# A change to a kernel

A Trainium2 kernel in raw Bass. Each change is traced through the code before it is run; then its result is given, and at the end why.

## The inputs

From the reference program:

~~~python
D_MODEL = 1024
BATCH = 1
SEQ = 512
DEPTH = 1
MIX_WIDTH = D_MODEL
CONV_WIDTH = MIX_WIDTH // 2
CONV_GROUPS = 8
CONV_K = 3
HGRN_WIDTH = MIX_WIDTH - CONV_WIDTH
HGRN_HEAD_DIM = 128
HGRN_HEADS = HGRN_WIDTH // HGRN_HEAD_DIM
CHUNK = 64
IN_COLS = 3 * CONV_WIDTH + 4 * HGRN_WIDTH
N_MEM = 256
MEM_HEADS = 4
MEM_HEAD_DIM = D_MODEL // MEM_HEADS
PEER_HEADS = 8
PEER_N_KEYS = 128
PEER_N_EXPERTS = PEER_N_KEYS * PEER_N_KEYS
PEER_DK = 128
PEER_TOPK = 16
PEER_BLOCK = 128
EPS = 1e-6
kernel_name = "hymba_conv_hgrn2_memxattn_peer"
_drawn_inputs = setup_inputs
def setup_inputs(seed: int = 0) -> dict:
    key = jax.random.key(seed)
    ks = jax.random.split(key, 24)
    f32 = jnp.float32
    L, D = DEPTH, D_MODEL
    def nrm(k, shape, scale):
        return jax.random.normal(k, shape, f32) * scale
    def gain(k, shape):
        return 1.0 + 0.02 * jax.random.normal(k, shape, f32)
    return {
        "x": jax.random.normal(ks[0], (BATCH, SEQ, D), f32),
        "mem": jax.random.normal(ks[1], (BATCH, N_MEM, D), f32),
        "mix_norm_w": gain(ks[2], (L, D)),
        "w_in": nrm(ks[3], (L, D, IN_COLS), D ** -0.5),
        "conv_w": nrm(ks[4], (L, CONV_K, CONV_WIDTH), CONV_K ** -0.5),
        "conv_norm_w": gain(ks[5], (L, CONV_WIDTH)),
        "hgrn_lb_logits": 0.1 * jax.random.normal(ks[6], (L + 1, HGRN_WIDTH), f32),
        "hgrn_norm_w": gain(ks[7], (L, HGRN_WIDTH)),
        "w_out": nrm(ks[8], (L, MIX_WIDTH, D), MIX_WIDTH ** -0.5),
        "xattn_norm_w": gain(ks[9], (L, D)),
        "mem_norm_w": gain(ks[10], (L, D)),
        "wq_mem": nrm(ks[11], (L, D, D), D ** -0.5),
        "wkv_mem": nrm(ks[12], (L, D, 2 * D), D ** -0.5),
        "wo_mem": nrm(ks[13], (L, D, D), D ** -0.5),
        "ffn_norm_w": gain(ks[14], (L, D)),
        "peer_w_query": nrm(ks[15], (L, D, PEER_HEADS * 2 * PEER_DK), D ** -0.5),
        "peer_sub_keys": nrm(ks[16], (L, PEER_HEADS, 2, PEER_N_KEYS, PEER_DK), PEER_DK ** -0.5),
        "peer_down": nrm(ks[17], (L, PEER_N_EXPERTS, D), D ** -0.5),
        "peer_up": nrm(ks[18], (L, PEER_N_EXPERTS, D), 0.5),
        "final_norm_w": gain(ks[19], (D,)),
    }
def setup_inputs(seed=0):
    import zlib
    import numpy as np
    out = dict(_drawn_inputs(seed))
    spreads = {}
    factors = {'hgrn_lb_logits': 4.178,
     'hgrn_norm_w': 3.102,
     'xattn_norm_w': 6.272,
     'mem_norm_w': 5.1,
     'final_norm_w': 8.062,
     'ffn_norm_w': 7.712}
    for name, (base, spread) in spreads.items():
        noise = np.random.default_rng([zlib.crc32(name.encode()), seed]).standard_normal(out[name].shape)
        drawn = base * np.exp(spread * noise) if base else spread * noise
        out[name] = __import__('jax').numpy.asarray(drawn.astype(out[name].dtype))
    for name, factor in factors.items():
        out[name] = (out[name] * factor).astype(out[name].dtype)
    return out
~~~

## The kernel

This version passes the check below. Parts that the changes do not touch are left out, as marked.

~~~python
from contextlib import ExitStack
import concourse.bass as bass
from concourse import mybir
F32 = mybir.dt.float32
F32R = mybir.dt.float32r
U32 = mybir.dt.uint32
ALU = mybir.AluOpType
ACT = mybir.ActivationFunctionType
AX_X = mybir.AxisListType.X
P = 128
D = 1024
KC = D // P
SEQ = 512
NT = SEQ // P
# ... lines 15 to 19 left out
CH = 64
NCH = SEQ // CH
MH = 4
DH = D // MH
PH = 8
NK = 128
TK = 16
# ... lines 27 to 29 left out
FRONT = 84
RAW0, RAW = 68, 16
USED = FRONT + RAW
ST = NT - 1
DT = NT - 1
DN = DT * P
TILES_LAST = (ST, 0, 1, 2)
EXP_AT = (16, 36, 56)
TURN_AT = (20, 40, 60)
# ... lines 39 to 45 stand in the diff
DCH = DN // CH
# ... lines 47 to 59 stand in the diff
    ctx = ExitStack()
    with ctx:
        def sem(name):
            return ctx.enter_context(nc.semaphore(name))
        KB = 256
        with ExitStack() as over:
            def aliased(name, kb, shape, now):
                if kb > now:
                    over.enter_context(nc.sbuf_tensor(f"pad{kb}", [P, (kb - now) * KB], F32))
                return over.enter_context(nc.sbuf_tensor(name, [P] + shape, F32R))
            w_low = aliased("w_low", 28, [RING, D], 0)
            w_hi = aliased("w_high", 44, [RING, D], 44)
            hT_half = [aliased("hT_high", 60, [KC, SEQ], 60), aliased("hT_low", 76, [KC, SEQ], 76)]
            up_lo = aliased("up_low", 92, [4, D], 92)
            up_hi = aliased("up_high", 140, [4, D], 108)
# ... lines 75 to 83 stand in the diff
        psum = ctx.enter_context(nc.psum_tensor("psum", [P, 8, 512], F32))
        def at(kb, n, *dims):
            where, kb = (kept, kb) if kb < 44 else (arena, kb - 60)
            a = where[:, int(kb * KB):int(kb * KB) + n]
            if len(dims) == 2:
                return a.rearrange("p (a b) -> p a b", a=dims[0])
            if len(dims) == 3:
                return a.rearrange("p (a b c) -> p a b c", a=dims[0], b=dims[1])
            return a
# ... lines 93 to 108 left out
        ring = at(28, RING * D, RING, D)
# ... lines 110 to 121 left out
        S = at(92, HH * NCH * P, HH, NCH, P)
# ... lines 123 to 127 left out
        qpT = at(108, 16 * DN, 16, DN)
        qpT_s = at(132, 16 * P, 16, P)
        hT_s = at(200, KC * P, KC, P)
        score = at(140, NT * 16 * NK, NT, 16 * NK)
        keysT = at(172, 16 * NK, 16, NK)
        class TopK:
            def __init__(self, lists, small):
                self.cand = at(lists, PH * TK * TK, PH, TK * TK)
                self.onehot = at(lists + 8, PH * TK * TK, PH, TK * TK)
                self.top = at(small, 16 * TK, 16, TK)
                self.topi = at(small + 1, 16 * TK, 16, TK)
                self.best = at(small + 3, PH * TK, PH, TK)
                self.pos = at(small + 3.5, PH * TK, PH, TK)
# ... lines 141 to 154 stand in the diff
        rows_a = [at(184 + 4 * j, D) for j in range(RING_A)]
        rows_b = [at(116 + 4 * j, D) for j in range(RING_B)]
        rows_c = [at(28 + 4 * j, D) if j < 4 else at(60 + 4 * j, D) for j in range(RING_C)]
        h_row = psum[:, 6:8, :].rearrange("p a b -> p (a b)")
# ... lines 159 to 165 stand in the diff
        hidr = at(196, 4 * DN, 4, DN)
        ld_mem, ld_vec, ld_fin, ld_keys = (sem(n) for n in ("ld_mem", "ld_vec", "ld_fin", "ld_keys"))
        ld_x = [sem(f"ld_x{t}") for t in range(NT)]
        wt = [sem(f"weight_slot{s}") for s in range(RING)]
        block_used = sem("block_used")
        high_ready = sem("high_ready")
        low_ready = sem("low_ready")
        ld_ffn, h_row_ready, idx_ready = sem("ld_ffn"), sem("h_row_ready"), sem("idx_ready")
        ld_a = [sem(f"ld_down_rows_a{j}") for j in range(RING_A)]
        ld_b = [sem(f"ld_down_rows_b{j}") for j in range(RING_B)]
        ld_c = [sem(f"ld_up_rows{j}") for j in range(RING_C)]
        dot_done, gel3_ready, sparse_added = sem("dot_done"), sem("gel3_ready"), sem("sparse_added")
        up_high, up_low = sem("up_high"), sem("up_low")
        consts = sem("consts")
        class Norm:
            def __init__(self, name, src, dst, hT, tiles, gain, col, banks):
                self.src, self.dst, self.hT, self.tiles, self.gain, self.col, self.banks = src, dst, hT, tiles, gain, col, banks
                self.root, self.h, self.tr, self.high, self.ready = (
                    sem(f"{name}_{s}") for s in ("root", "h", "transposed", "high", "ready"))
# ... lines 185 to 191 left out
        bank_free = sem("bank_free")
        i_out, k_out, v_out = sem("i_out"), sem("k_out"), sem("v_out")
        i_done, v_done = sem("i_done"), sem("v_done")
        lb_diff, lb_exp = sem("lb_diff"), sem("lb_exp")
        fg_ready, logf_ready, G_ready, expG_ready, qk_ready = (
            sem(n) for n in ("fg_ready", "logf_ready", "G_ready", "expG_ready", "qk_ready"))
        conv_y, conv_sq, conv_sum, conv_root = (sem(n) for n in ("conv_y", "conv_sq", "conv_sum", "conv_root"))
        a_zero = sem("a_zero")
        ke_tr, ke_out, a_done, a_ready = (sem(n) for n in ("ke_tr", "ke_out", "a_done", "a_ready"))
        u_done, s_ready, o_done, o_sq, o_sum, o_root = (
            sem(n) for n in ("u_done", "s_ready", "o_done", "o_sq", "o_sum", "o_root"))
        mix_done, x_mixed = sem("mix_done"), sem("x_mixed")
        q_out, sc_done, sc_max, sc_exp, p_ready, p_tr, pT_out, ao_done, ao_out = (
            sem(n) for n in ("q_out", "sc_done", "sc_max", "sc_exp", "p_ready", "p_tr", "pT_out", "ao_done", "ao_out"))
        att_done, x_att = sem("att_done"), sem("x_att")
        qp_out, pk_done, pk_out = sem("qp_out"), sem("pk_done"), sem("pk_out")
# ... lines 208 to 214 stand in the diff
        ld_hid = [sem(f"ld_hid{s}") for s in range(4)]
        hid_stored = [sem(f"hid_stored{s}") for s in range(2)]
        gelu_out, w_raw, w_high, w_ready, up_done, out_done, x_added = (
            sem(n) for n in ("gelu_out", "w_raw", "w_high", "w_ready", "up_done", "out_done", "x_added"))
        ao_high, y_ready = sem("ao_high"), sem("y_ready")
        fin_root, fin_y, out_stored = (sem(n) for n in ("fin_root", "fin_y", "out_stored"))
        dve_step, act_step, pool_step = sem("dve_step"), sem("act_step"), sem("pool_step")
# ... lines 222 to 234 left out
        def _(sp):
            def load_block(b, s):
                sp.dma_start(ring[:, s, :], front_w[bass.ds(b, 1)].rearrange("b p n -> (b p) n")).then_inc(wt[s], 16)
            def load_down(i, s):
                sp.dma_start(ring[:, s, :], down_in[bass.ds(i, 1)].rearrange("b p n -> (b p) n")).then_inc(wt[s], 16)
            for s in range(RING):
                sp.wait_ge(ld_x[1 + 2 * (s // 2)], 16)
                load_block(s, s)
            sp.dma_start(mem, mem_in.rearrange("(t p) d -> p t d", p=P)).then_inc(ld_mem, 16)
            sp.dma_start(fin_w, final_in.to_broadcast([P, D])).then_inc(ld_fin, 16)
            with sp.Fori(1, FRONT // RING) as r:
                for s in range(RING):
                    sp.wait_ge(block_used, r * RING + (s + 1 - RING))
                    load_block(r * RING + s, s)
            with sp.Fori(FRONT // RING, USED // RING) as r:
                for s in range(RING):
                    sp.wait_ge(block_used, r * RING + (s + 1 - RING))
                    load_block(r * RING + (s - RAW), s)
            with sp.Fori(0, NK // RING) as r:
                for s in range(RING):
                    sp.wait_ge(block_used, r * RING + (USED + s + 1 - RING))
                    load_down(r * RING + s, s)
            def load_up(i, s):
                sp.dma_start(uraw[:, s, :], up_in[bass.ds(i, 1)].rearrange("b p n -> (b p) n")).then_inc(ld_up[s], 16)
            def load_gates(i, s):
# ... lines 260 to 296 stand in the diff
            sp.wait_ge(out_stored, 16 * NT)
        @block.gpsimd
        def _(pool):
            step = Steps(pool, pool_step)
            nc.gpsimd.memset(eps, EPS).then_inc(consts, 1)
# ... lines 302 to 308 left out
            nc.gpsimd.affine_select(out=causal[:, CH:P], in_=causal[:, CH:P], compare_op=ALU.is_ge, fill=0.0,
                                    base=-CH, pattern=[[0, P - CH]], channel_multiplier=1).then_inc(consts, 1)
            nc.gpsimd.iota(iota, pattern=[[1, P]], base=0, channel_multiplier=0,
                           allow_small_or_imprecise_dtypes=True).then_inc(consts, 1)
            step(nc.gpsimd.memset(reset, 1.0))
            nc.gpsimd.memset(reset.rearrange("p (c t) -> p c t", t=CH)[:, :, 0:1], 0.0).then_inc(consts, 1)
            def low(b, s):
                pool.wait_ge(high_ready, b + 1)
# ... lines 317 to 323 stand in the diff
                if k < DOTS_A:
                    slot, landed, ring, ahead = k % RING_A, ld_a, rows_a, RING_A
                else:
                    slot, landed, ring, ahead = (k - DOTS_A) % RING_B, ld_b, rows_b, RING_B
                if k - ahead >= (0 if k < DOTS_A else DOTS_A):
                    pool.wait_ge(dot_done, k - ahead + 1)
                nc.gpsimd.indirect_dma_start(ring[slot], None, down_rows,
# ... lines 331 to 337 stand in the diff
                    while k < RING_A:
                        down_row(k)
                        k += 1
                while k < DOTS_A and i > FIRST_GATHER and (k - RING_A) * (AHEAD - 4 - FIRST_GATHER) < (i - FIRST_GATHER - 1) * (DOTS_A - RING_A):
                    down_row(k)
                    k += 1
            pool.wait_ge(hk_ready, DT)
            pool.wait_ge(hk_tr, DT)
            while k < DOTS_A + RING_B:
                down_row(k)
                k += 1
            for i in range(AHEAD + 2, NK):
                low(FRONT + i, i % 4)
                for _ in range(DOTS_STEP[i % PER_GROUP] if i < DURING else 2):
# ... lines 352 to 356 left out
            pool.wait_ge(block_used, USED + NK)
# ... lines 358 to 364 left out
        def _(act):
# ... lines 366 to 369 left out
            act.sem_inc(gelu_out, 2)
            act.sem_inc(gate_out, 3)
# ... lines 372 to 375 left out
            def root(u, t, n):
# ... lines 377 to 379 left out
                nc.scalar.activation(rs[:, cols], ms[:, cols], ACT.Exp, scale=-0.5).then_inc(u.root, 1)
            def norm_tiles(u, landed, count):
                for t in range(u.tiles):
                    act.wait_ge(landed[t], count[t])
# ... lines 384 to 386 left out
            def norm_high(u, chunks=range(KC)):
                for k in chunks:
                    act.wait_ge(u.tr, k + 1)
                    nc.scalar.activation(u.hT[0][:, k, 0:u.tiles * P], psum[:, u.banks[k % 4], 0:u.tiles * P], ACT.Copy,
                                         scale=vec[:, u.gain + k:u.gain + k + 1]).then_inc(u.high, 1)
            def high(b, s, landed):
                act.wait_ge(wt[s], landed)
                nc.scalar.activation(w_hi[:, s, :], ring[:, s, :], ACT.Copy).then_inc(high_ready, 1)
            def high_up(i, s, landed):
                act.wait_ge(ld_up[s], landed)
                nc.scalar.activation(up_hi[:, s, :], uraw[:, s, :], ACT.Copy).then_inc(up_high, 1)
            def weight_high(i, s):
                act.wait_ge(w_raw, i + 1)
                nc.scalar.activation(wgt_half[0][:, s, :], wraw[:, s, :], ACT.Copy).then_inc(w_high, 1)
            def ahead(b):
                act.wait_ge(block_used, b - 1)
# ... lines 403 to 413 left out
            for b in range(12):
                act.wait_ge(block_used, b + 1)
                high(b + 2, (b + 2) % 4, 16 * ((b + 2) // 4 + 1))
                function, dst = ((ACT.Sigmoid, pF), (ACT.Silu, pQ), (ACT.Silu, pG))[b // 4]
                nc.scalar.activation(dst[:, b % 4, :], psum[:, b % 4, :], function).then_inc(bank_free, 1)
# ... lines 419 to 429 left out
            nc.scalar.activation(expN, G, ACT.Exp, scale=-1.0).then_inc(expG_ready, 1)
# ... lines 431 to 434 left out
            for t in range(NT):
                nc.scalar.activation(iN[:, t, :], psum[:, 4 + t, :], ACT.Copy).then_inc(i_out, 1)
            def conv_square(c):
                act.wait_ge(conv_y, c + 1)
                nc.scalar.activation(pC[:, c, :], pV[:, c, :], ACT.Square, scale=0.5).then_inc(conv_sq, 1)
            def head_root(h):
                act.wait_ge(o_sum, h + 1)
                step(nc.scalar.activation(rinv[:, h, :], psum[:, 2 + h % 2, :], ACT.Ln, bias=eps))
                nc.scalar.activation(rinv[:, h, :], rinv[:, h, :], ACT.Exp, scale=-0.5).then_inc(o_root, 1)
            for b in range(16, 28):
                ahead(b)
                act.wait_ge(block_used, b + 1)
                nc.scalar.activation((pC, pV, pB)[(b - 16) % 3][:, (b - 16) // 3, :], psum[:, b % 2, :], ACT.Copy)\
                    .then_inc(bank_free, 1)
                if b == 19:
                    for h in range(HH):
                        act.wait_ge(ke_tr, h + 1)
                        nc.scalar.activation(keN[:, h, :], psum[:, 4 + h, :], ACT.Copy).then_inc(ke_out, 1)
# ... lines 453 to 467 left out
            def keys_out(block, b):
                ahead(block)
                act.wait_ge(block_used, block + 1)
                nc.scalar.activation(KT[:, b, :], psum[:, b % 2, 0:NM], ACT.Copy).then_inc(k_out, 1)
# ... lines 472 to 481 left out
            nc.scalar.activation(junk[:, SEQ:2 * SEQ], junk[:, 0:SEQ], ACT.Exp, scale=-0.5).then_inc(conv_root, 1)
# ... lines 483 to 502 left out
            for b in range(KC):
                act.wait_ge(block_used, 52 + b + 1)
                nc.scalar.activation(qT[:, b, :], psum[:, QB[b % 4], :], ACT.Copy).then_inc(q_out, 1)
                ahead(52 + b)
            def attention_exp(h):
                act.wait_ge(sc_max, h + 1)
                for t in range(NT):
                    bank = 2 * ((h + 1) % 2) + t // 2
                    nc.scalar.activation(prob[:, h % 2, t, :], psum[:, bank, (t % 2) * NM:(t % 2 + 1) * NM], ACT.Exp,
                                         scale=DH ** -0.5, bias=nmx[:, 4 * (h % 2) + t:4 * (h % 2) + t + 1],
                                         accum_out=den[:, 4 * (h % 2) + t:4 * (h % 2) + t + 1]).then_inc(sc_exp, 1)
            attention_exp(0)
            for h in range(MH):
                for m in range(MT):
                    act.wait_ge(p_tr, MT * h + m + 1)
                    nc.scalar.activation(pT[:, h % 2, m, :], psum[:, 4 + m, :], ACT.Copy).then_inc(pT_out, 1)
                if h + 1 < MH:
                    attention_exp(h + 1)
                for c in range(2):
                    act.wait_ge(ao_done, 2 * h + c + 1)
                    nc.scalar.activation(hT_half[0][:, 2 * h + c, :], psum[:, 6 + c, :], ACT.Copy).then_inc(ao_high, 1)
            act.dma_start(keysT, keys_in).then_inc(ld_keys, 16)
            act.dma_start(ffn_row, ffn_in.to_broadcast([P, D])).then_inc(ld_ffn, 16)
# ... lines 526 to 532 left out
            for k in range(KC):
                act.wait_ge(ffns.tr, k // 4 + 1)
                nc.scalar.activation(hT_s[:, k, :], psum[:, k // 4, k % 4 * P:(k % 4 + 1) * P], ACT.Copy,
                                     scale=vec[:, V_FFN + k:V_FFN + k + 1]).then_inc(ffns.ready, 1)
# ... lines 537 to 540 left out
            def sparse_query_out(g):
                act.wait_ge(block_used, RAW0 + 4 * g + 4)
                nc.scalar.activation(qpT_s[:, 4 * g:4 * g + 4, :], psum[:, 2 + g % 2, :].rearrange("p (a b) -> p a b", a=4),
                                     ACT.Copy).then_inc(qs_out, 1)
# ... lines 545 to 552 left out
            def query_out(j, s, landed, used):
                act.wait_ge(block_used, used - 2)
                high(None, (s + 2) % 4, landed)
                act.wait_ge(block_used, used)
                nc.scalar.activation(qpT[:, bass.ds(j, 1), :], psum[:, 4 + s:5 + s, 0:DN], ACT.Copy).then_inc(qp_out, 1)
            query_out(0, 0, 16 * (FRONT // 4 + 1), FRONT + 1)
            for g in range(4):
                act.wait_ge(ks_done, g + 1)
                nc.scalar.activation(score[:, ST, g * 512:(g + 1) * 512], psum[:, g % 3, :], ACT.Copy).then_inc(ks_out, 1)
            for s in range(1, 4):
                query_out(s, s, 16 * ((FRONT + s + 2) // 4 + 1), FRONT + s + 1)
            with act.Fori(1, 3) as r:
                for s in range(4):
                    query_out(r * 4 + s, s, r * 16 + 16 * ((FRONT + s + 2) // 4 + 1), r * 4 + (FRONT + s + 1))
            for j in range(12, 16):
                query_out(j, j % 4, 16 * ((FRONT + j + 2) // 4 + 1), FRONT + j + 1)
                if j == 13:
                    act.wait_ge(best_ready, 1)
                    nc.scalar.activation(sparse_k.ebest, sparse_k.ebest, ACT.Exp).then_inc(e_ready, 1)
            for c in range(4 * DT):
                act.wait_ge(pk_done, c + 1)
# ... lines 574 to 582 stand in the diff
                nc.scalar.activation(hid[s % 2], psum[:, 4 + s % 2, 0:DN], ACT.Gelu).then_inc(gelu_out, 1)
                act.wait_ge(gelu_out, done)
# ... lines 585 to 591 stand in the diff
                        early(r * 4 + s, s, r * 16 + 16 * ((USED + s + 2) // 4 + 1), r * 4 + (USED + s + 1),
                              r * 32 + 16 * (s // 2), r * 4 + (s + 3))
            for i in range(4):
                early_at(i)
            for n in range(DT):
                early_tiles(TURN_AT[n - 1] if n else 4, EXP_AT[n])
                act.wait_ge(best_ready, n + 2)
# ... lines 599 to 616 stand in the diff
                for m in (2 * n, 2 * n + 1):
                    act.wait_ge(gate_done, m + 1)
                    nc.scalar.activation(
                        stage[:, c % 2, :, m % 16 * 4:(m % 16 + 1) * 4],
                        psum[:, m % 3, :].rearrange("p (n i) -> p i n", n=4), ACT.Copy).then_inc(gate_out, 1)
                if k == CH // TB - 1:
# ... lines 623 to 634 stand in the diff
            nc.scalar.activation(gel3, dot3, ACT.Gelu).then_inc(gel3_ready, 1)
            high_up(3, 3, 16)
            for s in range(4):
                weight_high(s, s)
            with act.Fori(1, NK // 4) as r:
                for s in range(4):
                    act.wait_ge(up_done, r * 4 + (s - 3))
# ... lines 642 to 644 left out
            for n, t in enumerate(TILES_LAST):
# ... lines 646 to 651 left out
                nc.scalar.activation(rs[:, t:t + 1], ms[:, t:t + 1], ACT.Exp, scale=-0.5).then_inc(fin_root, 1)
        @block.vector
        def _(dve):
            step = Steps(dve, dve_step)
            def norm_rows(u):
# ... lines 657 to 661 left out
                if whole < u.tiles:
                    dve.wait_ge(u.root, 2)
                    for c in (slice(0, D // 2), slice(D // 2, D)):
                        for t in range(whole, u.tiles):
                            nc.vector.tensor_scalar(u.dst[:, t, c], u.src[:, t, c], rs[:, u.col + t:u.col + t + 1], None,
                                                    ALU.mult).then_inc(u.h, 1)
            def norm_gain(u):
                for k in range(KC):
                    dve.wait_ge(u.high, k + 1)
                    nc.vector.scalar_tensor_tensor(u.hT[1][:, k, 0:u.tiles * P], psum[:, u.banks[k % 4], 0:u.tiles * P],
                                                   vec[:, u.gain + k:u.gain + k + 1], u.hT[0][:, k, 0:u.tiles * P].bitcast(F32),
                                                   ALU.mult, ALU.subtract).then_inc(u.ready, 1)
# ... lines 674 to 679 left out
            nc.vector.tensor_tensor(lbm[:, 8:12], l1, lbm[:, 0:4], ALU.subtract).then_inc(lb_diff, 1)
# ... lines 681 to 686 left out
            for h in range(HH):
# ... lines 688 to 690 left out
                nc.vector.tensor_scalar(kk[:, h, :], pF[:, h, :], -1.0, 1.0, ALU.mult, ALU.add).then_inc(fg_ready, 1)
# ... lines 692 to 698 left out
            nc.vector.tensor_copy(gend.rearrange("p (c t) -> p c t", t=1), Gc[:, :, CH - 1:CH]).then_inc(G_ready, 1)
            dve.wait_ge(G_ready, 1)
            dve.wait_ge(expG_ready, 2)
            nc.vector.tensor_tensor(Gc, gend.rearrange("p (c t) -> p c t", t=1).to_broadcast([P, HH * NCH, CH]), Gc,
                                    ALU.subtract).then_inc(G_ready, 1)
# ... lines 704 to 707 left out
            nc.vector.tensor_tensor(G, kk, G, ALU.mult).then_inc(qk_ready, 1)
            dve.wait_ge(bank_free, 16)
            def conv(c):
# ... lines 711 to 717 left out
                nc.vector.tensor_tensor(y, y, pB[:, c, :], ALU.mult).then_inc(conv_y, 1)
# ... lines 719 to 752 left out
            dve.wait_ge(block_used, 28)
# ... lines 754 to 769 left out
            def score_max(h):
# ... lines 771 to 775 left out
                nc.vector.tensor_scalar(nmx[:, o:o + NT], mx[:, o:o + NT], -DH ** -0.5, None, ALU.mult).then_inc(sc_max, 1)
            def probabilities(h):
# ... lines 778 to 780 left out
                for t in range(NT):
                    nc.vector.tensor_scalar(prob[:, h % 2, t, :], prob[:, h % 2, t, :], rden[:, o + t:o + t + 1], None,
                                            ALU.mult).then_inc(p_ready, 1)
            def attended(h):
                for c in range(2):
                    dve.wait_ge(ao_high, 2 * h + c + 1)
                    nc.vector.tensor_tensor(hT_half[1][:, 2 * h + c, :], psum[:, 6 + c, :],
                                            hT_half[0][:, 2 * h + c, :].bitcast(F32), ALU.subtract).then_inc(ao_out, 1)
# ... lines 789 to 806 left out
            def dots(first, count):
                for k in range(first, first + count):
                    if k < DOTS_A:
                        slot, landed, ring, n = k % RING_A, ld_a, rows_a, k // RING_A
                    else:
                        slot, landed, ring, n = (k - DOTS_A) % RING_B, ld_b, rows_b, (k - DOTS_A) // RING_B
                    dve.wait_ge(landed[slot], 16 * (n + 1))
# ... lines 814 to 835 left out
            def choose(scores, u, k, between_scores, between_cand, between_hot, hk_free):
# ... lines 837 to 854 left out
                for q in range(2):
                    step.put(nc.vector.tensor_tensor(
                        u.onehot.rearrange("p h (k a) -> p (h k) a", a=TK),
                        u.posf[:, q].rearrange("p h (k b) -> p (h k) b", b=1).to_broadcast([P, PH * TK, TK]),
                        iota_ps[:, 0:TK].rearrange("p (b a) -> p b a", b=1).to_broadcast([P, PH * TK, TK]), ALU.is_equal))
                    k = dots(k, 1 if between_hot > 3 * q else 0)
                    step.end()
                    step.put(nc.vector.tensor_tensor(
                        u.onehot.rearrange("p h (k a) -> p h k a", a=TK),
                        u.onehot.rearrange("p h (k a) -> p h k a", a=TK),
                        halff[:, :, q, :].rearrange("p h (b a) -> p h b a", b=1).to_broadcast([P, PH, TK, TK]), ALU.mult))
                    k = dots(k, 1 if between_hot > 3 * q + 1 else 0)
                    step.end()
                    step.put(nc.vector.tensor_reduce(u.hk[:, q, :], u.onehot.rearrange("p h (k a) -> p (h k) a", a=TK),
                                                     AX_X, ALU.add))
                    k = dots(k, 1 if between_hot > 3 * q + 2 else 0)
                    step.end()
                return k
            def gates_of(u, dst, exps):
# ... lines 874 to 889 stand in the diff
            dve.wait_ge(pk_out, 4 * DT)
# ... lines 891 to 902 stand in the diff
                    hot[:, s, 0, :].rearrange("p (n j) -> p n j", n=TB),
                    hkT[:, 0, n * TB:(n + 1) * TB].rearrange("p (n j) -> p n j", j=1).to_broadcast([P, TB, P]),
                    iota_ps.rearrange("p (n j) -> p n j", n=1).to_broadcast([P, TB, P]),
                    ALU.is_equal)
                for j in range(n * TB, (n + 1) * TB):
                    ins = nc.vector.tensor_scalar(hot[:, s, 1, j % TB * P:(j % TB + 1) * P], iota_ps, hkT[:, 1, j:j + 1],
                                                  hkT[:, 2, j:j + 1], ALU.is_equal, ALU.mult)
                ins.then_inc(hot_ready, 1)
            for n in range(STEPS):
                if n == 0:
                    dve.wait_ge(hkT_out, DT)
                if n >= HOTS:
                    dve.wait_ge(gate_done, 2 * (n + 1 - HOTS))
                hots(n, n % HOTS)
                kd = dots(kd, DOTS_STEP[n % PER_GROUP])
            kd = dots(kd, SLOTS - kd)
            def low_up(i, s):
                dve.wait_ge(up_high, i + 1)
                nc.vector.tensor_tensor(up_lo[:, s, :], uraw[:, s, :], up_hi[:, s, :].bitcast(F32),
                                        ALU.subtract).then_inc(up_low, 1)
            def sparse_up(k, s, landed, added):
                dve.wait_ge(ld_c[s], landed)
                if added is not None:
# ... lines 926 to 954 stand in the diff
            weight_low(NK - 1, 3)
            sparse_up(NK - 1, 7, 16 * (NK // RING_C), NK - 1)
            def accumulate(o):
                dve.wait_ge(out_done, o + 1)
                xs = x[:, o // 2, (o % 2) * 512:(o % 2 + 1) * 512]
                nc.vector.tensor_tensor(xs, xs, psum[:, o, :], ALU.add).then_inc(x_added, 1)
            def final(n, t):
                dve.wait_ge(fin_root, n + 1)
                nc.vector.scalar_tensor_tensor(fin_out[:, t, :], x[:, t, :], rs[:, t:t + 1], fin_w, ALU.mult, ALU.mult)\
# ... lines 964 to 973 left out
        def _(pe):
# ... lines 975 to 996 left out
            def columns(b, s, rhs, n, bank):
# ... lines 998 to 1001 left out
                ins.then_inc(block_used, 1)
            def turned_columns(u, b, bank):
                turn_tiles(u)
                pe.wait_ge(low_ready, b + 1)
                for k in range(KC):
# ... lines 1007 to 1009 left out
                    if k == KC - 1:
                        ins.then_inc(block_used, 1)
                    if k + 4 < KC:
                        turn_chunk(u, k + 4)
            def rows(b, lhs, banks, k0, tile_done=None, order=None):
# ... lines 1015 to 1024 left out
                ins.then_inc(block_used, 1)
# ... lines 1026 to 1048 left out
            def values(b0, bank):
                for s in range(4):
                    rows(b0 + s, memT_half, range(bank, bank + MT), 2 * s)
                pe.wait_ge(block_used, b0 + 4)
# ... lines 1053 to 1064 left out
            pe.wait_ge(block_used, 16)
# ... lines 1066 to 1091 left out
            for h in range(HH):
                for t in range(NT):
                    nc.tensor.matmul(psum[:, 4 + h, t * P:(t + 1) * P], iN[:, t, h * P:(h + 1) * P],
                                     aT[:, h, t * P:(t + 1) * P], start=True, stop=False, skip_group_check=True)
                    for n in (2 * t, 2 * t + 1):
                        if n == 0:
                            continue
                        ins = nc.tensor.matmul(psum[:, 4 + h, n * CH:(n + 1) * CH], S[:, h, n, :],
                                               pQ[:, h, n * CH:(n + 1) * CH], start=False, stop=(n % 2 == 1),
                                               skip_group_check=True)
# ... lines 1102 to 1123 left out
            def product(lhs, b0, done, first, order, parts=None):
                for hf in range(2):
# ... lines 1126 to 1131 left out
                    pe.wait_ge(block_used, b0 + 4 * hf + 4)
# ... lines 1133 to 1185 left out
            for q in range(RAW):
# ... lines 1187 to 1194 left out
                ins.then_inc(block_used, 1)
# ... lines 1196 to 1214 left out
            with pe.Fori(1, 4) as r:
                for s in range(4):
                    pe.wait_ge(qp_out, r * 4 + (s - 3))
                    columns(r * 4 + (68 + s), s, hT_half, DN, 4 + s)
            pe.wait_ge(ks_out, 4)
            for c in range(4 * DT):
                g, t = c // DT, c % DT
                pe.wait_ge(qp_out, max(4 * g + 4, {4: 13, 5: 14}.get(PB[c], 0)))
                if c >= 4:
                    pe.wait_ge(pk_out, c - 1 if c >= 10 else c - 3)
                for hp in range(4 * g, 4 * g + 4):
                    ins = nc.tensor.matmul(psum[:, PB[c], hp % 4 * NK:(hp % 4 + 1) * NK], qpT[:, hp, t * P:(t + 1) * P],
                                           keysT[:, hp, :], start=True, stop=True)
                ins.then_inc(pk_done, 1)
            def first_product(i, s):
# ... lines 1230 to 1245 stand in the diff
                pe.wait_ge(w_ready, i + 1)
                for o in range(2 * DT):
                    if first and o in (4, 5):
                        pe.wait_ge(gelu_out, NK - 1 + o - 4 + 1)
                    ins = three(psum[:, o, :], [w[:, s, (o // 2) * P:(o // 2 + 1) * P] for w in wgt_half],
# ... lines 1251 to 1253 left out
                if not last:
                    ins.then_inc(up_done, 1)
            pe.wait_ge(pk_out, 8)
            for n in range(DT):
                with pe.Fori(TURN_AT[n - 1] // 4 if n else 0, TURN_AT[n] // 4) as r:
                    for s in range(4):
                        first_product(r * 4 + s, s)
# ... lines 1261 to 1267 stand in the diff
                for h in range(12):
                    first_product(r * 12 + (AHEAD + h), h % 4)
                    gate_step(r * 12 + h, h)
            with pe.Fori(DURING // 4, NK // 4) as r:
                for s in range(4):
                    first_product(r * 4 + s, s)
            pe.wait_ge(gate_out, 2 * STEPS + 3)
# ... lines 1275 to 1277 left out
            with pe.Fori(1, NK // 4 - 1) as r:
                for s in range(4):
                    second_product(r * 4 + s, s)
            for s in range(4):
                second_product(NK - 4 + s, s, last=(s == 3))
# ... lines 1283 to 1321 left out
~~~

## The check

Each version is built for the chip and then run in the instruction-level simulator with its race detector on. The run must end, and the outputs must be finite and agree with the reference within bounds. A version can fail by a data race, a semaphore race, a deadlock, NaN or inf, wrong values, a read of memory that it has not written, or a refusal by the build. The simulator fills memory that was never written with NaN and refuses most reads of bytes that still belong to an earlier tile.

## Change 1, to the kernel above

~~~diff
--- before.py
+++ after.py
@@ -39,7 +39,7 @@
 AHEAD = TURN_AT[-1]
 TB = 8
 STEPS = DN // TB
-HOTS = 2
+HOTS = 3
 PER_GROUP = 6
 GROUPS = STEPS // PER_GROUP
 DURING = AHEAD + PER_GROUP * GROUPS
@@ -47,13 +47,15 @@
 GT = 4
 SLOTS = PH * TK
 RING_A, RING_B, RING_C = 5, 4, 8
-DOTS_SCORES = ((0, 0, 2, 2), (2, 2, 2, 2), (2, 2, 2, 2))
+DOTS_SCORES = ((2, 2, 2, 2),) * 3
 DOTS_CAND = (1, 1, 1, 1)
-DOTS_HOT = (6, 6, 4)
-DOTS_A = 48
-DOTS_STEP = (1, 1, 1, 1, 1, 1)
+DOTS_HOT = (6, 6, 6)
+DOTS_A = 54
+DOTS_STEP = (2, 1, 2, 1, 2, 1)
 DOTS_B = GROUPS * sum(DOTS_STEP)
-FIRST_GATHER = 4
+FIRST_GATHER = 0
+KEEP = 16
+SPILL = NK - KEEP
 V_MIX, V_CONV, V_HGRN, V_LB0, V_LB1, V_ATT, V_MEM, V_FFN, V_CW = 0, 8, 12, 16, 20, 24, 32, 40, 48
 NV = V_CW + 3 * CC
 def build(nc, x_in, mem_in, vecs_in, final_in, ffn_in, front_w, keys_in, down_in, down_rows, up_in, out, gate_dram, hid_dram):
@@ -75,9 +77,6 @@
             wgt_half = [aliased("wgt_high", 172, [4, DN], 156), aliased("wgt_low", 180, [4, DN], 178)]
             memT_half = [aliased("memT_high", 188, [KC, NM], 186), aliased("memT_low", 196, [KC, NM], 196)]
             w_half, up_half = (w_hi, w_low), (up_hi, up_lo)
-        with ExitStack() as over:
-            over.enter_context(nc.sbuf_tensor("pad_hot", [P, 92 * KB], F32))
-            hot = over.enter_context(nc.sbuf_tensor("hot", [P, HOTS, 3, TB * P], F32R))
         kept = ctx.enter_context(nc.sbuf_tensor("kept", [P, 44 * KB], F32))
         ctx.enter_context(nc.sbuf_tensor("under_w", [P, 16 * KB], F32))
         arena = ctx.enter_context(nc.sbuf_tensor("arena", [P, 146 * KB], F32))
@@ -141,14 +140,11 @@
                 self.posd = at(small + 4, PH * TK, PH, TK)
                 self.posf = at(small + 4.5, 2 * PH * TK, 2, PH, TK)
                 self.ebest = at(small + 5.5, PH * TK, PH, TK)
-                self.hk = at(small + 6, 4 * P, 4, P)
+                self.hk = at(small + 6, 3 * P, 3, P)
         dense_k, sparse_k = TopK(108, 124), TopK(184, 92)
         hk = dense_k.hk
         esum = at(27.75, 16)
-        glow = at(100, P)
-        gden = at(100.5, P)
-        ghigh = hot[:, 1, 0, 0:P]
-        hkT = at(132, 4 * DN, 4, DN)
+        hkT = at(132, 3 * DN, 3, DN)
         hid = [at(138, DN), at(204, DN)]
         idx3, gate3, dot3, gel3, w3 = (at(23.5 + 0.5 * j, SLOTS) for j in range(5))
         ffn_row = at(180, D)
@@ -159,7 +155,9 @@
         fin_out = at(60, NT * D, NT, D)
         iota_ps = psum[:, 3, 0:P]
         topf = psum[:, 1, 0:16 * TK].rearrange("p (a b) -> p a b", a=16)
+        hot = at(92, HOTS * 2 * TB * P, HOTS, 2, TB * P)
         stage = at(140, 2 * P * CH, 2, P, CH)
+        hid_kept = [at(156 + 1.5 * j if j < 10 else 186 + 1.5 * (j - 10), DN) for j in range(KEEP)]
         uraw = at(92, 4 * D, 4, D)
         wraw = at(108, 4 * DN, 4, DN)
         gates = [at(116 + 6 * q, DCH * GT * CH, DCH, GT * CH) for q in range(4)]
@@ -208,7 +206,7 @@
         qs_out, ks_done, ks_out = sem("qs_out"), sem("ks_done"), sem("ks_out")
         best_ready, e_ready, hk_ready, hk_tr, hkT_out = (
             sem(n) for n in ("best_ready", "e_ready", "hk_ready", "hk_tr", "hkT_out"))
-        hot_ready, hot_low, gate_done, gate_out = (sem(n) for n in ("hot_ready", "hot_low", "gate_done", "gate_out"))
+        hot_ready, gate_done, gate_out = (sem(n) for n in ("hot_ready", "gate_done", "gate_out"))
         stored = [sem(f"gates_stored{s}") for s in range(2)]
         ld_up = [sem(f"ld_up{s}") for s in range(4)]
         ld_gate = [sem(f"ld_gate{s}") for s in range(4)]
@@ -260,37 +258,38 @@
                 sp.dma_start(gates[s], gate_dram[:, :, bass.ds(i * CH, GT * CH)]).then_inc(ld_gate[s], 16)
             def load_hid(i, s):
                 sp.dma_start(hidr[:, s, :], hid_dram[bass.ds(i, 1)].rearrange("b p n -> (b p) n")).then_inc(ld_hid[s], 16)
+            def block_of(u):
+                return u + SPILL if u < KEEP else u - KEEP
             sp.wait_ge(gate_done, 2 * STEPS)
-            for s in range(4):
-                load_up(s, s)
+            for u in range(4):
+                load_up(block_of(u), u)
             for s in range(2):
                 sp.wait_ge(stored[s], 16 * (DCH // 2))
             sp.wait_ge(dot_done, SLOTS)
-            load_gates(0, 0)
+            for q in range(3):
+                load_gates(block_of(q * GT), q)
+            for u in range(4, KEEP):
+                if u % 4 == 0:
+                    if u > 4:
+                        sp.wait_ge(w_raw, u - 4)
+                    load_gates(block_of(u + 2 * GT), (u // 4 + 2) % 4)
+                sp.wait_ge(up_done, u - 3)
+                load_up(block_of(u), u % 4)
             for s in range(2):
-                sp.wait_ge(hid_stored[s], 16 * 2)
-            for s in range(4):
-                load_hid(s, s)
-            load_gates(4, 1)
-            load_gates(8, 2)
-            for s in range(2):
-                sp.wait_ge(hid_stored[s], 16 * NK // 2)
-            def next_block(i, s, quad_free=None, quad=True):
+                sp.wait_ge(hid_stored[s], 16 * (SPILL // 2))
+            def next_block(u, i, s, quad=True):
                 if s % 4 == 0 and quad:
-                    if quad_free is not None:
-                        sp.wait_ge(w_raw, quad_free)
+                    sp.wait_ge(w_raw, u - 4)
                     load_gates(i + 2 * GT, (s // 4 + 2) % 4)
-                sp.wait_ge(w_raw, i - 3)
+                sp.wait_ge(w_raw, u - 3)
                 load_hid(i, s % 4)
-                sp.wait_ge(up_done, i - 3)
+                sp.wait_ge(up_done, u - 3)
                 load_up(i, s % 4)
-            for i in range(4, 16):
-                next_block(i, i, i - 4 if i > 4 else None)
-            with sp.Fori(1, NK // 16 - 1) as r:
+            with sp.Fori(0, NK // 16 - 2) as r:
                 for s in range(16):
-                    next_block(r * 16 + s, s, r * 16 + (s - 4))
-            for i in range(NK - 16, NK):
-                next_block(i, i % 16, i - 4, i + 2 * GT < NK)
+                    next_block(r * 16 + (s + 16), r * 16 + s, s)
+            for u in range(NK - 16, NK):
+                next_block(u, u - KEEP, u % 16, u + 2 * GT < NK)
             for n, t in enumerate(TILES_LAST):
                 sp.wait_ge(fin_y, n + 1)
                 sp.dma_start(out[t * P:(t + 1) * P, :], fin_out[:, t, :]).then_inc(out_stored, 16)
@@ -317,7 +316,7 @@
                 nc.gpsimd.tensor_tensor(w_low[:, s, :], ring[:, s, :], w_hi[:, s, :].bitcast(F32),
                                         ALU.subtract).then_inc(low_ready, 1)
             nc.gpsimd.memset(aT, 0.0).then_inc(a_zero, 1)
-            with pool.Fori(0, FRONT // 4 + 1) as r:
+            with pool.Fori(0, FRONT // 4) as r:
                 for s in range(4):
                     low(r * 4 + s, s)
             def down_row(k):
@@ -331,7 +330,7 @@
                                              bass.IndirectOffsetOnAxis(idx3[:, k:k + 1].bitcast(U32), 0))\
                     .then_inc(landed[slot], 16)
             k = 0
-            for i in range(4, AHEAD + 2):
+            for i in range(AHEAD + 2):
                 low(FRONT + i, i % 4)
                 if i == FIRST_GATHER:
                     pool.wait_ge(idx_ready, 1)
@@ -574,9 +573,8 @@
                 nc.scalar.activation(score[:, c % DT, c // DT * 512:(c // DT + 1) * 512], psum[:, PB[c], :], ACT.Copy)\
                     .then_inc(pk_out, 1)
             def early(i, s, landed, used, slot_free, done):
-                if landed is not None:
-                    act.wait_ge(block_used, used - 2)
-                    high(None, (s + 2) % 4, landed)
+                act.wait_ge(block_used, used - 2)
+                high(None, (s + 2) % 4, landed)
                 act.wait_ge(block_used, used)
                 if slot_free is not None:
                     act.wait_ge(hid_stored[s % 2], slot_free)
@@ -585,7 +583,7 @@
                 act.dma_start(hid_dram[bass.ds(i, 1)].rearrange("b p n -> (b p) n"), hid[s % 2])\
                     .then_inc(hid_stored[s % 2], 16)
             def early_at(i):
-                early(i, i % 4, 16 * ((USED + i + 2) // 4 + 1) if i + 2 < NK else None, USED + i + 1, 16 * (i // 2) if i > 1 else None, i + 3)
+                early(i, i % 4, 16 * ((USED + i + 2) // 4 + 1), USED + i + 1, 16 * (i // 2) if i > 1 else None, i + 3)
             def early_tiles(i0, i1):
                 with act.Fori(i0 // 4, i1 // 4) as r:
                     for s in range(4):
@@ -599,18 +597,10 @@
                 nc.scalar.activation(dense_k.ebest, dense_k.ebest, ACT.Exp).then_inc(e_ready, 1)
                 early_tiles(EXP_AT[n], TURN_AT[n])
                 act.wait_ge(hk_tr, n + 1)
-                nc.scalar.activation(hkT[:, :, n * P:(n + 1) * P], psum[:, 0, :].rearrange("p (a b) -> p a b", a=4), ACT.Copy)\
+                nc.scalar.activation(hkT[:, :, n * P:(n + 1) * P], psum[:, 0, 0:3 * P].rearrange("p (a b) -> p a b", a=3), ACT.Copy)\
                     .then_inc(hkT_out, 1)
-            def hot_lows(n, s):
-                act.wait_ge(hot_ready, n + 1)
-                for j in range(TB):
-                    ins = nc.scalar.activation(hot[:, s, 2, j * P:(j + 1) * P], hot[:, s, 1, j * P:(j + 1) * P].bitcast(F32),
-                                               ACT.Copy, scale=hkT[:, 3, n * TB + j:n * TB + j + 1])
-                ins.then_inc(hot_low, 1)
-            act.wait_ge(hkT_out, DT)
             for n in range(STEPS):
                 c, k = n // (CH // TB), n % (CH // TB)
-                hot_lows(n, n % HOTS)
                 early_at(AHEAD + n)
                 if k == 0 and c >= 2:
                     act.wait_ge(stored[c % 2], 16 * (c // 2))
@@ -623,12 +613,18 @@
                     act.wait_ge(gate_out, 2 * (n + 1) + 3)
                     act.dma_start(gate_dram[:, c, :], stage[:, c % 2].rearrange("p i n -> p (i n)"))\
                         .then_inc(stored[c % 2], 16)
-            early_tiles(DURING, NK - 4)
-            for i in range(NK - 4, NK):
-                early_at(i)
-                if i == NK - 3:
-                    for s in range(2):
-                        act.wait_ge(stored[s], 16 * (DCH // 2))
+            early_tiles(DURING, SPILL)
+            for j in range(KEEP):
+                i = SPILL + j
+                if j == 0:
+                    act.wait_ge(stored[0], 16 * (DCH // 2))
+                if j == 10:
+                    act.wait_ge(stored[1], 16 * (DCH // 2))
+                if i + 2 < NK:
+                    act.wait_ge(block_used, USED + i - 1)
+                    high(None, (i + 2) % 4, 16 * ((USED + i + 2) // 4 + 1))
+                act.wait_ge(block_used, USED + i + 1)
+                nc.scalar.activation(hid_kept[j], psum[:, 4 + i % 2, 0:DN], ACT.Gelu).then_inc(gelu_out, 1)
                 if i >= NK - 3:
                     high_up(i - NK + 3, i - NK + 3, 16)
             act.wait_ge(dot_done, SLOTS)
@@ -874,16 +870,16 @@
                 dve.wait_ge(e_ready, exps)
                 step(nc.vector.tensor_reduce(esum[:, 0:PH], u.ebest, AX_X, ALU.add))
                 step(nc.vector.reciprocal(esum[:, 8:16], esum[:, 0:8]))
-                step(nc.vector.tensor_tensor(dst.rearrange("p (h k) -> p h k", k=TK), u.ebest,
-                                             esum[:, 8:16].rearrange("p (h k) -> p h k", k=1).to_broadcast([P, PH, TK]),
-                                             ALU.mult))
+                return nc.vector.tensor_tensor(dst.rearrange("p (h k) -> p h k", k=TK), u.ebest,
+                                               esum[:, 8:16].rearrange("p (h k) -> p h k", k=1).to_broadcast([P, PH, TK]),
+                                               ALU.mult)
             dve.wait_ge(qs_out, 4)
             step(nc.vector.tensor_copy(iota_ps, iota))
             dve.wait_ge(ks_out, 4)
             choose(score[:, ST, :], sparse_k, 0, (0, 0, 0, 0), (0, 0, 0, 0), 0, 0)
             nc.vector.scalar_tensor_tensor(idx3.bitcast(U32), sparse_k.hk[:, 0, :], float(NK), sparse_k.hk[:, 1, :],
                                            ALU.mult, ALU.add).then_inc(idx_ready, 1)
-            gates_of(sparse_k, gate3, 1)
+            step(gates_of(sparse_k, gate3, 1))
             dve.wait_ge(ld_ffn, 16)
             dve.wait_ge(qp_out, 16)
             step(nc.vector.tensor_tensor(h_row, hn[:, ST, :], ffn_row, ALU.mult))
@@ -891,12 +887,7 @@
             kd = 0
             for n in range(DT):
                 kd = choose(score[:, n, :], dense_k, kd, DOTS_SCORES[n], DOTS_CAND, DOTS_HOT[n], n)
-                gates_of(dense_k, hk[:, 2, :], n + 2)
-                step(nc.vector.tensor_copy(ghigh, hk[:, 2, :]))
-                step(nc.vector.tensor_tensor(glow, hk[:, 2, :], ghigh.bitcast(F32), ALU.subtract))
-                step(nc.vector.tensor_scalar(gden, ghigh.bitcast(F32), 1e-30, None, ALU.max))
-                step(nc.vector.reciprocal(gden, gden))
-                nc.vector.tensor_tensor(hk[:, 3, :], glow, gden, ALU.mult).then_inc(hk_ready, 1)
+                gates_of(dense_k, hk[:, 2, :], n + 2).then_inc(hk_ready, 1)
             assert kd == DOTS_A
             def hots(n, s):
                 nc.vector.tensor_tensor(
@@ -926,29 +917,32 @@
                     dve.wait_ge(sparse_added, added)
                 nc.vector.scalar_tensor_tensor(x[:, ST, :], rows_c[s], w3[:, bass.ds(k, 1)], x[:, ST, :],
                                                ALU.mult, ALU.add).then_inc(sparse_added, 1)
-            def weigh(i, s, quad, gate_landed, landed):
+            def weigh(i, s, quad, gate_landed, landed, kept_hid=None):
                 dve.wait_ge(ld_gate[quad], gate_landed)
-                dve.wait_ge(ld_hid[s % 4], landed)
+                if kept_hid is None:
+                    dve.wait_ge(ld_hid[s % 4], landed)
+                else:
+                    dve.wait_ge(gelu_out, landed)
                 nc.vector.tensor_tensor(
                     wraw[:, s % 4, :].rearrange("p (c n) -> p c n", n=CH),
-                    hidr[:, s % 4, :].rearrange("p (c n) -> p c n", n=CH),
+                    (hidr[:, s % 4, :] if kept_hid is None else kept_hid).rearrange("p (c n) -> p c n", n=CH),
                     gates[quad][:, :, (s % 4) * CH:(s % 4 + 1) * CH], ALU.mult).then_inc(w_raw, 1)
             def weight_low(i, s):
                 dve.wait_ge(w_high, i + 1)
                 nc.vector.tensor_tensor(wgt_half[1][:, s, :], wraw[:, s, :], wgt_half[0][:, s, :].bitcast(F32),
                                         ALU.subtract).then_inc(w_ready, 1)
-            weigh(0, 0, 0, 16, 16)
+            weigh(0, 0, 0, 16, SPILL + 3, hid_kept[0])
             dve.wait_ge(gel3_ready, 1)
             step(nc.vector.tensor_tensor(w3, gel3, gate3, ALU.mult))
             for s in range(15):
                 low_up(s, s % 4)
-                weigh(s + 1, s + 1, (s + 1) // 4, 16, 16 * ((s + 1) // 4 + 1))
+                weigh(s + 1, s + 1, (s + 1) // 4, 16, SPILL + s + 4, hid_kept[s + 1])
                 weight_low(s, s % 4)
                 sparse_up(s, s % 8, 16 * (s // 8 + 1), s if s else None)
             with dve.Fori(1, NK // 16) as r:
                 for s in range(16):
                     low_up(r * 16 + (s - 1), (s - 1) % 4)
-                    weigh(r * 16 + s, s, s // 4, r * 16 + 16, r * 64 + 16 * (s // 4 + 1))
+                    weigh(r * 16 + s, s, s // 4, r * 16 + 16, r * 64 + (16 * (s // 4 + 1) - 64))
                     weight_low(r * 16 + (s - 1), (s - 1) % 4)
                     sparse_up(r * 16 + (s - 1), (s - 1) % 8, r * 32 + 16 * ((s - 1) // 8 + 1), r * 16 + (s - 1))
             low_up(NK - 1, 3)
@@ -1230,16 +1224,13 @@
                 pe.wait_ge(gelu_out, i + 1)
                 columns(i + FRONT, s, hT_half, DN, 4 + s % 2)
             def gate_step(n, h):
-                pe.wait_ge(hot_low, n + 1)
+                pe.wait_ge(hot_ready, n + 1)
                 for m in range(2):
                     pe.wait_ge(gate_out, n * 2 + (m + 1))
                     for j in range(4 * m, 4 * m + 4):
-                        gate = psum[:, (2 * h + m) % 3, j % 4 * P:(j % 4 + 1) * P]
-                        nc.tensor.matmul(gate, hot[:, h % HOTS, 1, j * P:(j + 1) * P], hot[:, h % HOTS, 0, j * P:(j + 1) * P],
-                                         start=True, stop=False, skip_group_check=True)
-                        ins = nc.tensor.matmul(gate, hot[:, h % HOTS, 2, j * P:(j + 1) * P],
-                                               hot[:, h % HOTS, 0, j * P:(j + 1) * P], start=False, stop=True,
-                                               skip_group_check=True)
+                        ins = nc.tensor.matmul(psum[:, (2 * h + m) % 3, j % 4 * P:(j % 4 + 1) * P],
+                                               hot[:, h % HOTS, 1, j * P:(j + 1) * P], hot[:, h % HOTS, 0, j * P:(j + 1) * P],
+                                               start=True, stop=True)
                     ins.then_inc(gate_done, 1)
             def second_product(i, s, first=False, last=False):
                 pe.wait_ge(up_low, i + 1)
@@ -1261,7 +1252,7 @@
                 pe.wait_ge(hk_ready, n + 1)
                 if n:
                     pe.wait_ge(hkT_out, n)
-                for j in range(4):
+                for j in range(3):
                     ins = nc.tensor.transpose(psum[:, 0, j * P:(j + 1) * P], hk[:, j, :], ident)
                 ins.then_inc(hk_tr, 1)
             with pe.Fori(0, STEPS // 12) as r:
~~~

### Trace

**1. The diff, hunk by hunk.**
- Constants: HOTS 3, DOTS_* raised, DOTS_A 54, DOTS_STEP alternating 2 and 1, FIRST_GATHER 0, KEEP 16, SPILL 112.
- `hot` moves from an F32R alias to `at(92, ...)` in F32 with two planes. `hk`/`hkT` drop to three planes; `glow`, `gden`, `ghigh` go.
- `hid_kept`: 16 buffers at 156 and at 186. `hot_low` goes.
- SP: new block order `block_of`; gates, up and hid loads are regrouped, and the `hid_stored` waits move.
- Pool: the first loop is one trip shorter and `down_row` starts at i = 0.
- Act: `early` always calls `high`; `hkT` copies three planes; `hot_lows` goes; the last 16 gelus go to `hid_kept`.
- DVE: `gates_of` returns its last instruction; `weigh` may read `hid_kept` on `gelu_out`.
- PE: one matmul per gate, three transposes.

**2. Space map, in KiB.** DN = 384, so one hid row is 1.5.
- `hot`: 3·2·1024 floats = 24, at 92..116. `hkT`: 4.5, at 132..136.5.
- `stage`: 64, at 140..204, slots split at 172. `hid_kept`: 156..171 and 186..195.
- `gates[q]`: 6·256 floats = 6 each, so 116, 122, 128, and `gates[3]` = 134..140.
- `hid[0]` = 138..139.5, `hid[1]` = 204..205.5. `hidr` = 196..202. `wraw` = 108..114.
- The arena ends at 206. Everything fits.

**3. Does `hot` collide with its neighbours?** Slot 2 (108..116) lies on `dense_k.cand`, which the DVE finished with before `hots(0)`, itself behind `hkT_out` 3. `wraw` covers slot 2 later: `weigh` waits on `ld_gate`, whose load is issued after `sp.wait_ge(gate_done, 2 * STEPS)`. `uraw` loads sit behind the same wait. `rows_b` starts at 116, just past it. Clean.

**4. Slot rotation of `hot`.** `hots(3)` reuses slot 0 and waits `gate_done` 2, which is step 0 finished. PE uses h % 3 over trips of 12, and 12 is a multiple of 3. `hots(47)` waits 90, step 44. The reader now waits `hot_ready` n+1, incremented by the last `tensor_scalar`. DVE completions are in queue order (strict FIFO), so the increment covers the slot.

**5. Gate precision and operands.** Both matmul operands are F32, 128 columns, each a whole group with `start=True, stop=True`. Nothing accumulates, so clearing the bank's bits costs nothing. Dropping the low part loses no value if the operand is full F32; the keys matmul uses F32 operands likewise.

**6. `hk` chain.** `choose` writes planes 0 and 1 under `step`; the returned multiply writes plane 2 and increments `hk_ready`. PE transposes j = 0..2 into 384 columns of bank 0, and Act copies exactly those. No reader of plane 3 remains.

**7. Dots count.** Scores 8, cand 4 and hot 6 give 18 per tile, and 3·18 = 54 = DOTS_A, so the assert holds. The steps add 8·9 = 72, giving 126, then `dots(kd, SLOTS - kd)` adds 2.

**8. Can Pool, DVE and Act deadlock?** Low index 84 is down block 0; dense queries are 68..83, all in the shortened Fori(0, 21). Waiting for `idx_ready` after low(84) therefore blocks no dense query, and the index needs only `ks_out` and DVE work. Row k is issued at i > 1 + (k−5)·56/49.
- k = 11: i = 8, before Act stops at 16. k = 17: i = 15, before 20.
- k = 29: i = 29, before 36. k = 35: i = 36, before 40.
- k = 47: i = 50, before 56. k = 53: i = 56, before 60.

In the step phase Pool has issued 58 + c(n) rows after i = 62+n, while the DVE needs 54 + c(n); `DOTS_STEP[(62+n)%6]` has the same parity. The guard on k near 128 is in left-out lines. No cycle appears.

**9. `hid_kept` writes.** j = 0 waits `stored[0]` 48 before touching stage slot 0; j = 10 waits `stored[1]` 48 before slot 1. `up_high` at 140..156 and the `wgt` halves at 172..178 and 180..186 miss the buffers. `rows_a` (184..204) was consumed before `stage` reused it.

**10. `hid_kept` reads.** `gelu_out` starts at 2, so block 112+u raises it to 115+u. `weigh(0)` waits SPILL+3 = 115; `weigh(s+1)` waits 116+s. Exact. `weigh(16)` waits `ld_hid[0]` ≥ 64+16−64 = 16, its first load.

**11. SP order of blocks.** u = 0 uses block 112, u = 15 uses 127, u = 16 uses 0. Gates for quads 0..2 hold 112, 116, 120; u = 4 loads block 124 into quad 3; u = 8 waits `w_raw` 4 and loads block 0 into quad 0. The Fori covers u = 16..111, the tail 112..127. Hid, up and gate indices agree.

**12. Is `gates[3]` free at u = 4?** It spans 134..140, and `hid[0]` lies inside it. The last user of `hid[0]` is i = 110: gelu, then the store incrementing `hid_stored[0]` to 16·56. The old code waited for every hid store before its first load into quad 3. Now that wait, `sp.wait_ge(hid_stored[s], 16 * (SPILL // 2))`, stands after the u loop. At u = 4, `if u > 4` skips the `w_raw` wait and `load_gates(block_of(12), 3)` issues at once.

**13. Does another path close it?** SP earlier waits are `gate_done` 96, `stored` 48, `dot_done` 128, and for the down loads `block_used` up to USED+124. The last implies gelu 121 ran, hence that the store of i = 110 was issued on Act's queue. Issue is not completion: the Trainium skill's page on DMA says only the full semaphore count means the data has landed, and that nothing orders DMAs across engines. The last wait on `hid_stored[0]` by Act is in `early(110)`, for 16·55. Blocks 112 and up use `hid_kept` and never wait on it. `stored` counts older gate DMAs from other semaphores. Nothing orders the store's read of 138..139.5 before the SP load's write.

**14. Neighbouring bytes.** `hid[1]` at 204 meets no gate buffer. `gates[2]` (128..134) overlaps `hkT`, whose readers finished before `gate_done` 96.

**15. Weighing.** The rest of the change closes. The one fault is the unordered write into `hid[0]`, present on every schedule as a missing order, though in time the small store has probably ended long before. A detector that follows semaphores should report it; one that only sees overlap in time might not. The forecast is a data race between the hid store of block 110 and the load of `gates[3]`.

Verdict before the run: it fails with a data race (chance of passing: 14 in 100).

### Result

The version failed with a data race.

~~~text
RaceCondition: Single-core race (core 0)
WRITE(arena) without proper synchronization with prior op READ(arena) that updates hid_stored0 to 896, but this WRITE only waited on hid_stored0 >= 880. Both are SDMA packets (numbered per (queue, engine) ring, over the whole run, in the order their producers registered them): prior is packets on HWDGE queue of Activation (qActDynamicHW) engines 0,1,2,3,4,5,6,7,8,9,10,11,12,13,14,15 (#123 on engine 0); current is packets on HWDGE queue of SP (qSPDynamicHW) engines 0,1,2,3,4,5,6,7,8,9,10,11,12,13,14,15 (#237 on engine 0): different DMA queues, and nothing but a waited semaphore orders packets a [cut]
Prior Instruction I-3688 : ACT DMACopy wait:S[gelu_out]>=113 out=[dt.float32@hid_dram_set+5406720:[[384, 128], [1, 384]]] in=[dt.float32@arena_set+19968:[[37376, 128], [1, 384]]] queue=qActDynamicHW mode=Copy oob_is_err=True cce_op=AluOpType.bypass single_packet=False ant_dge_precooked=True  update:S[hid_stored0]+=16
Current Instruction I-212 :  SP DMACopy out=[dt.float32@arena_set+18944:[[37376, 128], [256, 6], [1, 256]]] in=[dt.float32@gate_dram_set+7936:[[8192, 768], [1, 1], [1, 256]]] queue=qSPDynamicHW mode=Copy oob_is_err=True cce_op=AluOpType.bypass single_packet=False ant_dge_precooked=False  update:S[ld_gate3]+=16
~~~

## Trying a fix

Steps 12 and 13 found it. Act DMA I-3688 reads `hid[0]` for block 110 (gelu 113) and raises `hid_stored0` to 896; SP DMA I-212, raising `ld_gate3`, overwrites those bytes having waited only 880. The 896 wait must precede the u loop; there it still covers both `hid[0]` and the later `load_hid` reads.

~~~diff
--- before.py
+++ after.py
@@ -269,4 +269,6 @@
             for q in range(3):
                 load_gates(block_of(q * GT), q)
+            for s in range(2):
+                sp.wait_ge(hid_stored[s], 16 * (SPILL // 2))
             for u in range(4, KEEP):
                 if u % 4 == 0:
@@ -276,6 +278,4 @@
                 sp.wait_ge(up_done, u - 3)
                 load_up(block_of(u), u % 4)
-            for s in range(2):
-                sp.wait_ge(hid_stored[s], 16 * (SPILL // 2))
             def next_block(u, i, s, quad=True):
                 if s % 4 == 0 and quad:
~~~

Each hid semaphore receives 56 stores, so 896 is reached and means the last read of `hid[0]` is over before quad 3 is loaded. Act reaches block 111 on down loads that SP has already issued, so the earlier wait closes no cycle. No bytes move. The remaining risk is a second fault in the rotated block order, hidden so far; the counts for gates, hid rows and `w_raw` agree, so a pass is expected. Chance of passing: 88 in 100.

The patched version passed the check.

The run confirms that no race is left in the simulator; the patched version was not run on a chip. The patch cures the fault. It gives up the overlap of the last hid stores with the up and gate loads of the u loop. At this place only the wait for `hid_stored[0]` is needed, since `hid[1]` meets no gate buffer; the wait for `hid_stored[1]` is needed only for the later `load_hid` reads.

## Why change 1 failed

The rule is in both the message and the Trainium skill's DMA page: only a waited completion semaphore orders such DMAs. In the passing kernel, `sp.wait_ge(hid_stored[s], 16 * NK // 2)` preceded the first load into quad 3. A chip is exposed too: a late store could send gate values to hid_dram. No chip run shows it.

The trace in hindsight. The forecast was right, and by the right cause. Steps 12 and 13 decided it.

Step 1 is false in "DOTS_* raised": `DOTS_CAND` stays (1, 1, 1, 1). Recounted, the numbers that decide the case hold, among them `block_used` USED+124 implying gelu 121.

Step 8 rested in part on left-out Pool lines. Step 15's doubt whether the detector follows semaphores is settled: it does. The pass of the patched version also bears out, for the simulator, the conclusions on space, dots, gate precision and `hid_kept`.

To carry over. When a wait is moved past a loop because some buffers no longer need it, check every load in that loop against all buffers sharing its bytes. Find the last store from each and the wait for that store's full semaphore count before the load is issued.
